# Decoder layer: modulated attention, gated linear recurrence, routed mixture of experts

A Trainium2 kernel in raw Bass, and a series of changes to it. Each change is traced through the code, then its result is given.

SP streams weight chunks through a 16-slot `ring`: 52 for the mixer, then 12 for each expert, four experts per loop turn. PE raises `chunk_used` once per chunk, on that chunk's last matmul, and `landed` tells PE that a chunk has arrived. Input projections alternate between PSUM banks 0 and 1, gates and weighted values use banks 2 and 3, and attention scores and probability transposes use banks 4 to 7. ACT moves the input projections, except V, out of PSUM and evaluates sigmoids, exponentials and roots, while DVE runs rope, softmax, the recurrence scan, gating and the expert picks. Every ordering between engines is a hand-written semaphore count, so the order of calls on each queue decides which counts can be reached.

## The inputs

The reference program's inputs, by name, type and shape:

~~~text
x: float32 [1, 256, 1024]
c: float32 [1, 1024]
positions: int32 [1, 256]
w_ada: float32 [1, 1024, 6144]
b_ada: float32 [1, 6144]
g_pre_mix: float32 [1, 1024]
g_post_mix: float32 [1, 1024]
w_in: float32 [1, 1024, 5632]
b_in: float32 [1, 5632]
sinks: float32 [1, 16]
conv_w: float32 [1, 4, 1024]
conv_b: float32 [1, 1024]
w_rg: float32 [1, 8, 128, 128]
b_rg: float32 [1, 1024]
w_ig: float32 [1, 8, 128, 128]
b_ig: float32 [1, 1024]
lru_a: float32 [1, 1024]
w_out: float32 [1, 1024, 1024]
b_out: float32 [1, 1024]
g_pre_ffn: float32 [1, 1024]
g_post_ffn: float32 [1, 1024]
w_router: float32 [1, 1024, 32]
b_router: float32 [1, 32]
w_e1: float32 [1, 32, 1024, 2048]
b_e1: float32 [1, 32, 2048]
w_e2: float32 [1, 32, 1024, 1024]
b_e2: float32 [1, 32, 1024]
~~~

## The kernel

This version passes the check below. Parts that the changes do not touch are left out, as marked.

~~~python
from contextlib import ExitStack
import numpy as np
import concourse.bass as bass
import concourse.mybir as mybir
F32 = mybir.dt.float32
BF16 = mybir.dt.bfloat16
I32 = mybir.dt.int32
U32 = mybir.dt.uint32
ALU = mybir.AluOpType
ACT = mybir.ActivationFunctionType
AX = mybir.AxisListType
P = 128
D = 1024
T = 256
TT = T // P
KT = D // P
HEADS, KV_HEADS, HEAD_DIM = 16, 4, 64
HALF = HEAD_DIM // 2
GROUP = HEADS // KV_HEADS
CONV = 4
EXPERTS, TOP_K = 32, 4
LIMIT, ALPHA = 7.0, 1.702
LRU_C = 8.0
EPS = 1e-6
ROPE_THETA = 10000.0
NEG = -1.0e30
GELU_A = 0.044715
GELU_B = 2.0 * float(np.sqrt(2.0 / np.pi))
BLOCK = 64
PASSES = T // BLOCK
# ... lines 31 to 33 left out
RING = 16
SLOT = 2048
PROJ_W = 256
N_ADA_A = KT
LX = [N_ADA_A + i for i in range(4)]
QC = [LX[-1] + 1 + i for i in range(4)]
KC = QC[-1] + 1
VC = KC + 1
GATES_A = VC + 1
LY_A = [GATES_A + 1, GATES_A + 2]
GATES_B = LY_A[-1] + 1
LY = [*LY_A, GATES_B + 1, GATES_B + 2]
GATES = (GATES_A, GATES_B)
GL = [LY[-1] + 1 + i for i in range(4)]
GA = [GL[-1] + 1 + i for i in range(4)]
ADA_B = [GA[-1] + 1 + i for i in range(2 * KT)]
WO = [ADA_B[-1] + 1 + i for i in range(4)]
MIXER_CHUNKS = WO[-1] + 1
E1_CHUNKS, E2_CHUNKS = KT, KT // 2
EXPERT_CHUNKS = E1_CHUNKS + E2_CHUNKS
UNROLL = 4
assert UNROLL * EXPERT_CHUNKS % RING == 0
TURNS = UNROLL * EXPERT_CHUNKS // RING
PROJ = [*LX, *QC, KC, VC, *LY, *GL, *GA]
R_C, R_GPRE, R_BADA, R_BIN, R_CONVW, R_CONVB, R_BRG, R_BIG, R_LRUA = 0, 8, 16, 32, 64, 96, 104, 112, 120
def layer(nc, a, out):
    with ExitStack() as ctx:
        def sb(name, shape, dt=F32):
            return ctx.enter_context(nc.sbuf_tensor(name, shape, dt))
        def sem(name):
            return ctx.enter_context(nc.semaphore(name))
        ps = ctx.enter_context(nc.psum_tensor("ps", [P, 8, 512], F32))
# ... lines 66 to 113 left out
        def v3(t, at, a_, b_):
            return t[:, at:at + a_ * b_].rearrange("p (a b) -> p a b", a=a_)
        def v4(t, at, a_, b_, c_):
            return t[:, at:at + a_ * b_ * c_].rearrange("p (a b c) -> p a b c", a=a_, b=b_)
# ... lines 118 to 194 left out
        def loads(n):
            return n // RING + 1 + sum(g <= n and g % RING == n % RING for g in GATES)
        def wait_chunk(eng, n):
            eng.wait_ge(landed[n % RING], 16 * loads(n))
        def wait_expert_chunk(eng, r, m, turn):
            n = MIXER_CHUNKS + r * EXPERT_CHUNKS + m
            eng.wait_ge(landed[n % RING], turn * (16 * TURNS) + 16 * loads(n))
        def expert_slot(r, m):
            return (MIXER_CHUNKS + r * EXPERT_CHUNKS + m) % RING
        def all_experts(eng, body, pool=None):
            groups = EXPERTS // UNROLL
            with eng.Fori(0, groups) as q:
                body(q, q, None)
# ... lines 208 to 218 left out
        def _(sp):
            def load(n, dst, src):
                if n >= RING:
                    sp.wait_ge(chunk_used, n - RING + 1)
                sp.dma_start(dst, src).then_inc(landed[n % RING], 16)
            w_ada = a["w_ada"][0].rearrange("(k p) n -> k p n", p=P)
# ... lines 225 to 227 left out
            starts = {**{n: LX0 + PROJ_W * i for i, n in enumerate(LX)},
                      **{n: Q0 + PROJ_W * i for i, n in enumerate(QC)}, KC: K0, VC: V0,
                      **{n: LY0 + PROJ_W * i for i, n in enumerate(LY)},
                      **{n: GA0 + PROJ_W * i for i, n in enumerate(GA)},
                      **{n: GL0 + PROJ_W * i for i, n in enumerate(GL)}}
            for n in range(LX[0], GA[-1] + 1):
                slot = ring[:, n % RING, :]
                if n in GATES:
# ... lines 236 to 249 left out
            w_e2 = a["w_e2"][0].rearrange("e (c k p) n -> e c p k n", k=2, p=P)
            def experts(turn, q, p):
                for r in range(UNROLL):
                    for m in range(EXPERT_CHUNKS):
                        n = MIXER_CHUNKS + r * EXPERT_CHUNKS + m
                        sp.wait_ge(chunk_used, turn * (UNROLL * EXPERT_CHUNKS) + (n - RING + 1))
                        slot = ring[:, n % RING, :]
                        if m < E1_CHUNKS:
                            src = w_e1[bass.ds(q * UNROLL + r, 1), m].rearrange("e p n -> (e p) n")
                        else:
                            slot = slot.rearrange("p (k n) -> p k n", k=2)
                            src = w_e2[bass.ds(q * UNROLL + r, 1), m - E1_CHUNKS].rearrange("e p k n -> (e p) k n")
                        sp.dma_start(slot, src).then_inc(landed[n % RING], 16)
            all_experts(sp, experts)
        @block.tensor
        def _(pe):
# ... lines 266 to 270 left out
            for k in range(N_ADA_A):
                wait_chunk(pe, k)
                for n in range(2 * KT):
                    mm = pe.matmul(ps[:, 0, n:n + 1], ring[:, k % RING, n * P:(n + 1) * P], silu_c[:, k:k + 1],
                                   start=(k == 0 and n == 0), stop=(k == KT - 1), skip_group_check=True)
                mm.then_inc(chunk_used, 1)
                if k in (1, 3):
                    t = k // 2
# ... lines 279 to 283 left out
            def proj_bank_free(j):
# ... lines 285 to 288 left out
                elif PROJ[j - 2] == VC:
                    pe.wait_ge(v_done, 1)
                elif PROJ[j - 2] in LY:
                    pe.wait_ge(ly_in, 2 * LY.index(PROJ[j - 2]) + 2)
                elif PROJ[j - 2] in GL + GA:
                    pe.wait_ge(gate_in, 2 * (GL + GA).index(PROJ[j - 2]) + 2)
                else:
                    pe.wait_ge(proj_read, j - 1)
            def project_tile(j, i):
                n = PROJ[j]
                w = ring[:, n % RING, :].rearrange("p (k n) -> p k n", k=KT)
                dst = ps[:, j % 2, i * T:(i + 1) * T]
                if i == 0:
                    proj_bank_free(j)
                    wait_chunk(pe, n)
                for k in range(KT):
                    if j == 0 and i == 0:
                        pe.wait_ge(h_dve if k < KT // 2 else h_act, k % (KT // 2) + 1)
                    if n == VC:
                        mm = pe.matmul(dst, h_t[:, k, i * P:(i + 1) * P], w[:, k, :], start=(k == 0), stop=(k == KT - 1))
                    else:
                        mm = pe.matmul(dst, w[:, k, i * P:(i + 1) * P], h_t[:, k, :], start=(k == 0), stop=(k == KT - 1))
                if i == 1:
                    mm.then_inc(chunk_used, 1)
            def gates(half):
                wait_chunk(pe, GATES[half])
                w = ring[:, GATES[half] % RING, 0:1024].rearrange("p (g n e) -> p g n e", g=2, n=4)
                for n in range(4 * half, 4 * half + 4):
                    pe.wait_ge(conv_done, n + 1)
                    if n >= 2:
                        pe.wait_ge(gates_read, n - 1)
                    for g in range(2):
                        mm = pe.matmul(ps[:, 2 + n % 2, g * T:(g + 1) * T], w[:, g, n % 4, :], xc[:, n, :],
                                       start=True, stop=True)
                    if n % 4 == 3:
                        mm.then_inc(chunk_used, 1)
                    else:
                        mm.then_inc(gates_ps, 1)
            for j in range(len(LX) + len(QC) + 2):
                project_tile(j, 0)
                project_tile(j, 1)
            gates(0)
            def scores(g):
                pe.wait_ge(rope_q, 5)
                pe.wait_ge(k_rep_done, 1)
                if g:
                    pe.wait_ge(prob_t_done, GROUP * g)
                for blk in range(2):
                    for h in range(GROUP):
                        half = slice(h % 2 * HEAD_DIM, (h % 2 + 1) * HEAD_DIM)
                        dst = ps[:, 4 + h, 0:P] if blk == 0 else ps[:, 4 + h, P:3 * P]
                        mm = pe.matmul(dst, q_r[half, 2 * g + h // 2, blk * P:(blk + 1) * P],
                                       k_rep[half, g, 0:(blk + 1) * P], start=True, stop=True,
                                       tile_position=(h % 2 * HEAD_DIM, 0))
                mm.then_inc(scores_ps, 1)
            def transposes(g):
                for h in range(GROUP):
                    pe.wait_ge(prob_done, GROUP * g + h + 1)
                    for b in range(3):
                        mm = pe.transpose(ps[:, 4 + h, b * P:(b + 1) * P], prob[:, h, b * P:(b + 1) * P], ident[:, :])
                    mm.then_inc(prob_t_ps, 1)
            def weighted_values(g):
                for h in range(GROUP):
                    tile_no = 2 * g + h // 2
                    pe.wait_ge(prob_t_done, GROUP * g + h + 1)
                    if h == 0:
                        pe.wait_ge(v_done, 1)
                        if g == 0:
                            pe.wait_ge(gates_read, KT)
                        else:
                            pe.wait_ge(attn_done, 2 * g)
                    at = (h % 2) * HEAD_DIM
                    v = v_sb[:, :, g * HEAD_DIM:(g + 1) * HEAD_DIM]
                    dst = ps[at:at + HEAD_DIM, 2 + tile_no % 2, :]
                    pe.matmul(dst[:, 0:P], v[:, 0], prob[:, h, 0:P], start=True, stop=True)
                    pe.matmul(dst[:, P:2 * P], v[:, 0], prob[:, h, P:2 * P], start=True, stop=False)
                    mm = pe.matmul(dst[:, P:2 * P], v[:, 1], prob[:, h, 2 * P:3 * P], start=False, stop=True)
                    mm.then_inc(pv_ps, 1)
            for u in range(len(LY) + len(GL) + len(GA)):
                if u == 2:
                    gates(1)
                if u % 2 and 3 <= u <= 9:
                    weighted_values((u - 3) // 2)
                if u % 2 and u <= 7:
                    scores((u - 1) // 2)
                project_tile(10 + u, 0)
                if u % 2 == 0 and 2 <= u <= 8:
                    transposes((u - 2) // 2)
                project_tile(10 + u, 1)
            for i, n in enumerate(ADA_B):
                half, k = divmod(i, KT)
                wait_chunk(pe, n)
                if i == 0:
                    pe.wait_ge(prob_t_done, HEADS)
                for c in range(4):
                    mm = pe.matmul(ps[32 * c:32 * (c + 1), 4 + half, :], silu_c[:, k:k + 1].broadcast_to([P, 32]),
                                   ring[:, n % RING, 512 * c:512 * (c + 1)], start=(k == 0), stop=(k == KT - 1),
                                   tile_position=(0, 32 * c))
                mm.then_inc(chunk_used, 1)
            pe.wait_ge(gate_in, 2 * KT)
            pe.wait_ge(attn_done, KT)
            for i, n in enumerate(WO):
                wait_chunk(pe, n)
                w = ring[:, n % RING, :].rearrange("p (k n) -> p k n", k=2)
                for k in (2 * i, 2 * i + 1):
                    pe.wait_ge(merged, k + 1)
                    for t in range(TT):
                        for c in range(2):
                            mm = pe.matmul(ps[:, 2 * t + c, :], attn[:, k, t * P:(t + 1) * P],
                                           w[:, k % 2, 512 * c:512 * (c + 1)], start=(k == 0), stop=(k == KT - 1))
                mm.then_inc(chunk_used, 1)
                pe.wait_ge(mod_row_done, 1)
                for b in (2 * i, 2 * i + 1):
# ... lines 402 to 441 left out
            pe.wait_ge(combined, 1)
            def experts(turn, q, p):
                for r in range(UNROLL):
                    done = turn * UNROLL + r
                    pe.wait_ge(picked, done + 1)
                    for k in range(KT):
                        for t in range(TT):
# ... lines 449 to 456 left out
                    for k in range(KT):
                        if k == 0:
                            pe.wait_ge(hsel_done, done + 1)
                        wait_expert_chunk(pe, r, k, turn)
                        w = ring[:, expert_slot(r, k), :]
                        for b in range(2):
                            for c in range(2):
                                mm = pe.matmul(ps[64 * c:64 * (c + 1), 4 + b, :], hsel[:, k, :],
                                               w[:, b * D + 512 * c:b * D + 512 * (c + 1)], start=False, stop=(k == KT - 1),
                                               tile_position=(0, 64 * c))
                        mm.then_inc(chunk_used, 1)
                    pe.wait_ge(act_done, done + 1)
                    for c in range(4):
                        mm = pe.transpose(ps[:, 6 + c // 2, c % 2 * P:(c % 2 + 1) * P], g_u[:, c * P:(c + 1) * P], ident[:, :])
                    mm.then_inc(act_t_ps, 1)
                    for t in range(TT):
                        mm = pe.transpose(ps[:, 4, t * P:(t + 1) * P], scat[:, t].rearrange("p a s -> p (a s)"), ident[:, :])
                    mm.then_inc(act_t_ps, 1)
                    pe.wait_ge(act_t_a, done + 1)
                    pe.wait_ge(act_t_d, done + 1)
                    for k in range(KT):
                        if k % 2 == 0:
                            wait_expert_chunk(pe, r, E1_CHUNKS + k // 2, turn)
                        w = ring[:, expert_slot(r, E1_CHUNKS + k // 2), :]
                        for c in range(2):
# ... lines 482 to 484 left out
                        if k % 2:
                            mm.then_inc(chunk_used, 1)
                    pe.wait_ge(scat_t_done, done + 1)
                    pe.wait_ge(o_done, done + 1)
                    for t in range(TT):
                        for c in range(2):
# ... lines 491 to 495 left out
        def _(dve):
            steps = [0]
            def step(ins):
                ins.then_inc(dve_step, 1)
                steps[0] += 1
                return steps[0]
            def then(n=None):
                dve.wait_ge(dve_step, steps[0] if n is None else n)
# ... lines 504 to 538 left out
            dve.tensor_scalar(red, red, 3.1415925, -3.1415925, ALU.min, ALU.max).then_inc(angle_done, 1)
            dve.wait_ge(chunk_used, N_ADA_A)
            step(dve.tensor_tensor(mod_a[:, :], ps[:, 0, 0:2 * KT], cols[:, R_BADA:R_BADA + 2 * KT], ALU.add))
            then()
# ... lines 543 to 576 left out
            def rope(c):
                raw = qk_raw[:, c % 2]
                dst = q_r[:, 2 * c:2 * c + 2, :] if c < 4 else k_r
                dve.wait_ge(proj_read, len(LX) + c + 1)
                dve.wait_ge(rope_done, 1)
                if c:
                    dve.wait_ge(rope_q, c)
                for quad in range(4):
                    other = quad ^ 1
# ... lines 586 to 589 left out
                then()
                dve.tensor_tensor(dst, dst, swap, ALU.add).then_inc(rope_q, 1)
            for c in range(4):
                conv(c)
            for c in range(5):
                rope(c)
            dve.wait_ge(rope_q, 5)
            for g in range(KV_HEADS):
                for half in range(2):
                    ins = dve.tensor_copy(k_rep[64 * half:64 * (half + 1), g, :], k_r[64 * (g % 2):64 * (g % 2 + 1), g // 2, :])
            ins.then_inc(k_rep_done, 1)
            dve.wait_ge(chunk_used, VC + 1)
            dve.tensor_tensor(v_sb[:, :, :], ps[:, 1, :].rearrange("p (t n) -> p t n", t=TT),
                              b_v[:, None, :].broadcast_to([P, TT, PROJ_W]), ALU.add).then_inc(v_done, 1)
            def lru_squares(b):
                for n in range(4):
                    dve.wait_ge(th_done, 4 * b + n + 1)
                    step(dve.tensor_tensor(lru_tmp[:, n % 2, :], g_a[:, n, :], g_a[:, n, :], ALU.mult))
                    then()
                    dve.scalar_tensor_tensor(g_r[:, n, :], lru_tmp[:, n % 2, :], 1.0, g_r[:, n, :], ALU.add,
                                             ALU.mult).then_inc(m2_done, 1)
            def lru_states(b):
                for n in range(4):
                    dve.wait_ge(mult_done, b + 1)
                    dve.wait_ge(ix_done, 4 * b + n + 1)
                    dve.tensor_tensor(g_i[:, n, :], g_i[:, n, :], g_r[:, n, :], ALU.mult).then_inc(u_done, 1)
                for n in range(4):
                    dve.wait_ge(u_done, 4 * b + n + 1)
                    dve.tensor_tensor_scan(xc[:, 4 * b + n, :], g_a[:, n, :], g_i[:, n, :], 0.0, ALU.mult,
                                           ALU.add).then_inc(state_done, 1)
            def softmax_max(g):
                dve.wait_ge(scores_ps, g + 1)
                if g:
                    dve.wait_ge(pv_ps, GROUP * g)
                for h in range(GROUP):
                    dve.tensor_tensor_reduce(prob[:, h, 0:P], ps[:, 4 + h, 0:P], mask[:, 1, :], 1.0, NEG, ALU.add, ALU.max,
                                             smax[:, h, 0:1])
                    ins = dve.tensor_tensor_reduce(prob[:, h, P:3 * P], ps[:, 4 + h, P:3 * P],
                                                   mask[:, :, :].rearrange("p a b -> p (a b)"), 1.0, NEG,
                                                   ALU.add, ALU.max, smax[:, h, 1:2])
                step(ins)
                then()
                step(dve.tensor_scalar(smax[:, :, :], smax[:, :, :], -HEAD_DIM ** -0.5, None, ALU.mult))
                then()
                sink = sinks[:, GROUP * g:GROUP * (g + 1), None].broadcast_to([P, GROUP, 2])
                nsink = neg_sinks[:, GROUP * g:GROUP * (g + 1), None].broadcast_to([P, GROUP, 2])
                step(dve.tensor_tensor(smax[:, :, :], smax[:, :, :], nsink, ALU.min))
                then()
                dve.tensor_tensor(snk[:, :, :], smax[:, :, :], sink, ALU.add).then_inc(smax_done, 1)
            def softmax_scale(g):
                dve.wait_ge(exp_done, g + 1)
                step(dve.tensor_tensor(ssum[:, :, :], ssum[:, :, :], snk[:, :, :], ALU.add))
                then()
                step(dve.reciprocal(ssum[:, :, :], ssum[:, :, :]))
                then()
                for h in range(GROUP):
                    dve.tensor_scalar(prob[:, h, 0:P], prob[:, h, 0:P], ssum[:, h, 0:1], None, ALU.mult)
                    dve.tensor_scalar(prob[:, h, P:3 * P], prob[:, h, P:3 * P], ssum[:, h, 1:2], None,
                                      ALU.mult).then_inc(prob_done, 1)
            def attn_out(g):
                for m in range(2 * g, 2 * g + 2):
                    dve.wait_ge(pv_ps, 2 * m + 2)
                    dve.wait_ge(lg_done, m + 1)
                    dve.tensor_copy(attn[:, m, :], ps[:, 2 + m % 2, 0:T]).then_inc(attn_done, 1)
            def gelu_in(n):
                i = n % 2
                dve.wait_ge(ly_in, n + 1)
                step(dve.tensor_scalar(ly2[:, i, :], ly2[:, i, :], GELU_A, 1.0, ALU.mult, ALU.add))
                then()
                dve.tensor_tensor(ly2[:, i, :], ly2[:, i, :], ly[:, i, :], ALU.mult).then_inc(z_done, 1)
            def gelu_out(n):
                dve.wait_ge(zsig_done, n + 1)
                dve.tensor_tensor(attn[:, n, :], ly[:, n % 2, :], sg[:, n % 2, :], ALU.mult).then_inc(gelu_done, 1)
            def state_gelu(n):
                dve.wait_ge(state_done, n + 1)
                dve.wait_ge(gelu_done, n + 1)
                dve.tensor_tensor(xc[:, n, :], xc[:, n, :], attn[:, n, :], ALU.mult).then_inc(lg_done, 1)
            def gate_lru(n):
                dve.wait_ge(gate_in, n + 1)
                dve.wait_ge(lg_done, n + 1)
                dve.tensor_tensor(xc[:, n, :], gate[:, n % 2, :], xc[:, n, :], ALU.mult).then_inc(gate_used, 1)
            def gate_attn(n):
                dve.wait_ge(gate_in, KT + n + 1)
                dve.wait_ge(attn_done, n + 1)
                dve.tensor_tensor(attn[:, n, :], gate[:, n % 2, :], attn[:, n, :], ALU.mult).then_inc(gate_used, 1)
                dve.wait_ge(gate_used, KT + n + 1)
                dve.tensor_tensor(attn[:, n, :], attn[:, n, :], xc[:, n, :], ALU.add).then_inc(merged, 1)
            lru_squares(0)
            gelu_in(0)
            lru_states(0)
            gelu_out(0)
            gelu_in(1)
            gelu_out(1)
            state_gelu(0)
            state_gelu(1)
            softmax_max(0)
            softmax_scale(0)
            for n in (2, 3):
                gelu_in(n)
                gelu_out(n)
                state_gelu(n)
            gelu_in(4)
            gelu_out(4)
            lru_squares(1)
            gelu_in(5)
            gelu_out(5)
            attn_out(0)
            softmax_max(1)
            lru_states(1)
            softmax_scale(1)
            for n in (6, 7):
                gelu_in(n)
                gelu_out(n)
            for n in range(4, 8):
                state_gelu(n)
            gate_lru(0)
            gate_lru(1)
            for g in (2, 3):
                attn_out(g - 1)
                softmax_max(g)
                softmax_scale(g)
                for n in range(4 * g - 6, 4 * g - 2):
                    if n < KT:
                        gate_lru(n)
            gate_attn(0)
            gate_attn(1)
            attn_out(3)
            for n in range(2, KT):
                gate_attn(n)
            dve.wait_ge(late_loaded, 16 * 11)
            for half in range(2):
                dve.wait_ge(chunk_used, ADA_B[KT * half + KT - 1] + 1)
                step(dve.tensor_tensor(mod_row[:, half, :], ps[:, 4 + half, :], bada_row[:, half, :], ALU.add))
                then()
                if half:
                    step(dve.tensor_scalar(mod_row[:, half, :], mod_row[:, half, :], plus1[:, 0:1], None, ALU.add))
                    then()
                ins = dve.tensor_tensor(mod_row[:, half, :], mod_row[:, half, :], gain_row[:, half, :], ALU.mult)
            ins.then_inc(mod_row_done, 1)
            bc = [g1_bc, sh2_bc, a2_bc, g2_bc]
            for b in range(8):
                dve.wait_ge(bc_ps, b + 1)
                dve.tensor_copy(bc[b // 2][:, (b % 2) * 512:(b % 2 + 1) * 512], ps[:, 6 + b % 2, :]).then_inc(bc_done, 1)
            dve.wait_ge(chunk_used, WO[-1] + 1)
            for t in range(TT):
                dve.tensor_tensor(y_sb[:, t, :], ps[:, 2 * t:2 * t + 2, :].rearrange("p a b -> p (a b)"), b_out,
# ... lines 736 to 785 left out
            dve.wait_ge(rank_ps, 1)
            step(dve.reduce_max(passes_f[:, 0:1], ps[:, 2, 2 * EXPERTS:3 * EXPERTS], axis=AX.X))
            step(dve.scalar_tensor_tensor(rank[:, :, :], ps[:, 2, 0:2 * EXPERTS].rearrange("p (t e) -> p t e", t=TT), 1.0,
                                          hit[:, :, :], ALU.add, ALU.mult))
            then()
            step(dve.tensor_scalar(rank[:, :, :], rank[:, :, :], 1.0, None, ALU.subtract))
            for i in range(1, PASSES):
                step(dve.tensor_scalar(passes_f[:, i:i + 1], passes_f[:, 0:1], float(i * BLOCK), None, ALU.is_gt))
            then()
            step(dve.tensor_tensor(passes_f[:, 1:2], passes_f[:, 1:2], passes_f[:, 2:3], ALU.add))
            then()
            dve.wait_ge(route_t_ps, 1)
            dve.tensor_copy(route_wt[:, :], ps[0:EXPERTS, 4, 0:T]).then_inc(route_t_done, 1)
            dve.tensor_tensor(more_i[:, :], passes_f[:, 1:2], passes_f[:, 3:4], ALU.add).then_inc(rank_done, 1)
            def experts(turn, q, p):
                for r in range(UNROLL):
                    done = turn * UNROLL + r
                    e = q * UNROLL + r
                    dve.wait_ge(chunk_used, turn * (UNROLL * EXPERT_CHUNKS) + (MIXER_CHUNKS + r * EXPERT_CHUNKS - E2_CHUNKS + 1))
                    if p is not None and r == 0:
                        dve.wait_ge(rank_done, p + 2)
                    for t in range(TT):
                        dve.tensor_scalar(pick[:, t, :], slot_no[:, 0, :], rank[:, t, bass.ds(e, 1)], None, ALU.is_equal)
                        dve.tensor_scalar(scat[:, t].rearrange("p a s -> p (a s)"), slot_no[:, :, :].rearrange("p a s -> p (a s)"),
                                          rank[:, t, bass.ds(e, 1)], route_w[:, t, bass.ds(e, 1)], ALU.is_equal, ALU.mult)
                    dve.tensor_scalar(bias_pick[:, :], ones[0:EXPERTS, 0:BLOCK], ident[0:EXPERTS, bass.ds(e, 1)], None,
                                      ALU.mult).then_inc(picked, 1)
                    dve.wait_ge(gathered, done + 1)
                    dve.tensor_copy(hsel[:, :, :], ps[:, 7, :].rearrange("p (k s) -> p k s", k=KT)).then_inc(hsel_done, 1)
                    dve.wait_ge(chunk_used, turn * (UNROLL * EXPERT_CHUNKS) + MIXER_CHUNKS + r * EXPERT_CHUNKS + E1_CHUNKS)
                    dve.tensor_scalar(g_c, ps[:, 4, :], LIMIT, None, ALU.min).then_inc(g_done, 1)
                    dve.tensor_scalar(u_c, ps[:, 5, :], LIMIT, -LIMIT, ALU.min, ALU.max).then_inc(g_done, 1)
                    dve.wait_ge(g_done, done * 3 + 2)
                    dve.scalar_tensor_tensor(u_c, u_c, 1.0, g_c, ALU.add, ALU.mult).then_inc(g_done, 1)
                    dve.wait_ge(sig_done, done + 1)
                    dve.wait_ge(g_done, done * 3 + 3)
                    dve.tensor_tensor(g_u, u_c, s_g, ALU.mult).then_inc(act_done, 1)
                    dve.wait_ge(act_t_ps, done * 2 + 1)
                    dve.tensor_copy(act_t[:, 0:2].rearrange("p a b c -> p (a b c)"), ps[:, 6, 0:T]).then_inc(act_t_d, 1)
                    dve.wait_ge(chunk_used, turn * (UNROLL * EXPERT_CHUNKS) + MIXER_CHUNKS + (r + 1) * EXPERT_CHUNKS)
                    dve.tensor_copy(o_sb, ps[:, 6, :]).then_inc(o_done, 1)
            def next_pass(p):
                dve.wait_ge(picked, (p + 1) * EXPERTS)
                dve.tensor_scalar(rank[:, :, :], rank[:, :, :], float(BLOCK), None, ALU.subtract).then_inc(rank_done, 1)
# ... lines 830 to 840 left out
        def _(act):
            def load(dst, src, s):
                act.dma_start(dst, src).then_inc(s, 16)
            def rows_of(name):
                return a[name].rearrange("l (r p) -> (l r) p", p=P)
# ... lines 846 to 883 left out
            def bias_in(base, n):
                at = R_BIN + (base - LX0) // P + n
                return cols[:, at:at + 1]
            for c in range(4):
                act.wait_ge(chunk_used, LX[c] + 1)
                for i in range(2):
                    ins = act.activation(lx[:, 2 * c + i, CONV - 1:], ps[:, c % 2, i * T:(i + 1) * T], ACT.Identity,
                                         bias=bias_in(LX0, 2 * c + i))
                ins.then_inc(proj_read, 1)
            for c in range(5):
                act.wait_ge(chunk_used, (QC[c] if c < 4 else KC) + 1)
                if c >= 2:
                    act.wait_ge(rope_q, c - 1)
                for i in range(2):
                    ins = act.activation(qk_raw[:, c % 2, i, :], ps[:, c % 2, i * T:(i + 1) * T], ACT.Identity,
                                         bias=cols_qk[:, 2 * c + i:2 * c + i + 1])
                ins.then_inc(proj_read, 1)
            def gate_sigmoids(b):
                for n in range(4 * b, 4 * b + 4):
                    if n % 4 == 3:
                        act.wait_ge(chunk_used, GATES[b] + 1)
                    else:
                        act.wait_ge(gates_ps, 3 * b + n % 4 + 1)
                    if n == 4:
                        act.wait_ge(state_done, 4)
                    act.activation(g_r[:, n % 4, :], ps[:, 2 + n % 2, 0:T], ACT.Sigmoid, bias=cols[:, R_BRG + n:R_BRG + n + 1])
                    act.activation(g_i[:, n % 4, :], ps[:, 2 + n % 2, T:2 * T], ACT.Sigmoid,
                                   bias=cols[:, R_BIG + n:R_BIG + n + 1]).then_inc(gates_read, 1)
            def gate_powers(b):
                act.wait_ge(decay_done, 1)
                for n in range(4 * b, 4 * b + 4):
                    act.wait_ge(gates_read, n + 1)
                    act.activation(g_a[:, n % 4, :], g_r[:, n % 4, :], ACT.Exp, scale=decay[:, 0, n:n + 1]).then_inc(a_done, 1)
                for n in range(4 * b, 4 * b + 4):
                    act.wait_ge(a_done, n + 1)
                    act.activation(g_r[:, n % 4, :], g_r[:, n % 4, :], ACT.Tanh, scale=decay[:, 1, n:n + 1]).then_inc(th_done, 1)
            def gate_roots(b):
                act.wait_ge(m2_done, 4 * b + 4)
                act.activation(z_gate[:, 0:1024], z_gate[:, 0:1024], ACT.Sqrt).then_inc(mult_done, 1)
            def exps(g):
                act.wait_ge(smax_done, g + 1)
                for h in range(GROUP):
                    for b, sl in ((0, slice(0, P)), (1, slice(P, 3 * P))):
                        act.activation(prob[:, h, sl], prob[:, h, sl], ACT.Exp, bias=smax[:, h, b:b + 1],
                                       scale=HEAD_DIM ** -0.5, accum_out=ssum[:, h, b:b + 1])
                act.activation(snk[:, :, :], snk[:, :, :], ACT.Exp).then_inc(exp_done, 1)
            def prob_t(g):
                for h in range(GROUP):
                    act.wait_ge(prob_t_ps, GROUP * g + h + 1)
                    act.activation(prob[:, h, :], ps[:, 4 + h, 0:3 * P], ACT.Copy).then_inc(prob_t_done, 1)
            def read_ly(n):
                i = n % 2
                j = PROJ.index(LY[n // 2])
                if i == 0:
                    act.wait_ge(chunk_used, LY[n // 2] + 1)
                if n == 0:
                    act.wait_ge(rope_q, 5)
                if n >= 2:
                    act.wait_ge(gelu_done, n - 1)
                src = ps[:, j % 2, i * T:(i + 1) * T]
                act.activation(ly[:, i, :], src, ACT.Identity, bias=bias_in(LY0, n))
                act.activation(ly2[:, i, :], src, ACT.Square, bias=bias_in(LY0, n)).then_inc(ly_in, 1)
            def gelu_sig(n):
                act.wait_ge(z_done, n + 1)
                act.activation(sg[:, n % 2, :], ly2[:, n % 2, :], ACT.Sigmoid, scale=GELU_B).then_inc(zsig_done, 1)
            def read_gate(n):
                base, m = (GL0, n) if n < KT else (GA0, n - KT)
                chunk = (GL if n < KT else GA)[m // 2]
                i = n % 2
                if i == 0:
                    act.wait_ge(chunk_used, chunk + 1)
                if n >= 2:
                    act.wait_ge(gate_used, n - 1)
                act.activation(gate[:, i, :], ps[:, PROJ.index(chunk) % 2, i * T:(i + 1) * T], ACT.Sigmoid,
                               bias=bias_in(base, m)).then_inc(gate_in, 1)
            gate_sigmoids(0)
            gate_powers(0)
            read_ly(0)
            gate_roots(0)
            gelu_sig(0)
            read_ly(1)
            gelu_sig(1)
            exps(0)
            for n in (2, 3):
                read_ly(n)
                gelu_sig(n)
            gate_sigmoids(1)
            prob_t(0)
            read_ly(4)
            gelu_sig(4)
            gate_powers(1)
            read_ly(5)
            gelu_sig(5)
            gate_roots(1)
            exps(1)
            for n in (6, 7):
                read_ly(n)
                gelu_sig(n)
            prob_t(1)
            read_gate(0)
            read_gate(1)
            exps(2)
            act.wait_ge(state_done, KT)
            load(x1, a["x"][0].rearrange("(t p) d -> p t d", p=P), x_again)
            load(b_out, a["b_out"][0:1, :].broadcast_to([P, D]), late_loaded)
            act.wait_ge(gelu_done, KT)
            for quad in range(4):
                src = a["b_ada"][0:1, 2 * D:6 * D].rearrange("l (h c n) -> l h c n", h=2, c=4)[:, :, quad, :]
                load(bada_row[32 * quad:32 * quad + 1, :, :], src, late_loaded)
            read_gate(2)
            read_gate(3)
            prob_t(2)
            read_gate(4)
            read_gate(5)
            exps(3)
            read_gate(6)
            read_gate(7)
            prob_t(3)
            for n in range(8, 2 * KT):
                read_gate(n)
            act.wait_ge(late_set, 1)
            for half, quad, name, part in ((0, 0, "g_post_mix", 0), (0, 1, "g_post_mix", 1), (1, 0, "g_pre_ffn", 0),
                                           (1, 1, "g_pre_ffn", 1), (1, 2, "g_post_ffn", 0), (1, 3, "g_post_ffn", 1)):
                load(gain_row[32 * quad:32 * quad + 1, half, :], a[name][0:1, 512 * part:512 * (part + 1)], late_loaded)
            for t in range(TT):
                act.wait_ge(y_done, t + 1)
                act.activation(junk, y_sb[:, t, :], ACT.Square, accum_out=stats[:, t:t + 1]).then_inc(act_step, 1)
                act.wait_ge(act_step, 3 + t)
                act.activation(stats[:, t:t + 1], stats[:, t:t + 1], ACT.Sqrt, bias=eps[:, 0:1], scale=1.0 / D).then_inc(y_sq, 1)
            for t in range(TT):
                act.wait_ge(x1_done, t + 1)
                act.activation(junk, x1[:, t, :], ACT.Square, accum_out=stats[:, 4 + t:5 + t]).then_inc(act_step, 1)
                act.wait_ge(act_step, 5 + t)
                act.activation(stats[:, 4 + t:5 + t], stats[:, 4 + t:5 + t], ACT.Sqrt, bias=eps[:, 0:1],
                               scale=1.0 / D).then_inc(x1_sq, 1)
            load(b_e1[0:EXPERTS, :], a["b_e1"][0], moe_loaded)
            act.wait_ge(bc_done, 8)
# ... lines 1021 to 1025 left out
            for t in range(TT):
                act.wait_ge(top_done, t + 1)
                act.activation(top_w[:, t, 0:TOP_K], top8[:, t, 0:TOP_K], ACT.Exp, bias=top_w[:, t, 4:5],
                               accum_out=top_w[:, t, 6:7]).then_inc(topexp_done, 1)
            def experts(turn, q, p):
                for r in range(UNROLL):
                    done = turn * UNROLL + r
                    act.wait_ge(g_done, done * 3 + 1)
                    act.activation(s_g, g_c, ACT.Sigmoid, scale=ALPHA).then_inc(sig_done, 1)
                    act.wait_ge(act_t_ps, done * 2 + 1)
                    act.activation(act_t[:, 2:4].rearrange("p a b c -> p (a b c)"), ps[:, 7, 0:T], ACT.Copy).then_inc(act_t_a, 1)
                    act.wait_ge(act_t_ps, done * 2 + 2)
                    act.activation(scat_t[:, :, :], ps[:, 4, 0:T].rearrange("p (t s) -> p t s", t=TT), ACT.Copy).then_inc(scat_t_done, 1)
            more = all_experts(act, experts)
# ... lines 1040 to 1080 left out
_INS = ["x", "c", "positions", "w_ada", "b_ada", "g_pre_mix", "g_post_mix", "w_in", "b_in", "sinks", "conv_w", "conv_b",
        "w_rg", "b_rg", "w_ig", "b_ig", "lru_a", "w_out", "b_out", "g_pre_ffn", "g_post_ffn", "w_router", "b_router",
        "w_e1", "b_e1", "w_e2", "b_e2"]
def kernel(**inputs):
# ... lines 1085 to 1091 left out
    arrays["in_inv_freq"] = np.tile(freqs.astype(np.float32), P // HALF).reshape(P, 1)
    for name, v in arrays.items():
        aps[name[3:]] = nc.dram_tensor(name, v.shape, mybir.dt.from_np(v.dtype), kind="ExternalInput").ap()
    out = nc.dram_tensor("out_0", (1, T, D), F32, kind="ExternalOutput").ap()
# ... lines 1096 to 1099 left out
~~~

## The check

Each version is built for the chip and then run in the instruction-level simulator with its race detector on. The run must end, and the outputs must be finite and agree with the reference within bounds. A version can fail by a data race (a PSUM bank conflict among them), a semaphore race, a deadlock, NaN or inf, wrong values, a read of memory that it has not written, or a refusal by the build. The simulator fills memory that was never written with NaN and refuses most reads of bytes that still belong to an earlier tile.

## Change 1, to the kernel above

This one passes the check and is taken as given; some later changes start from it.

~~~diff
--- before.py
+++ after.py
@@ -364,17 +364,16 @@
                     pe.matmul(dst[:, P:2 * P], v[:, 0], prob[:, h, P:2 * P], start=True, stop=False)
                     mm = pe.matmul(dst[:, P:2 * P], v[:, 1], prob[:, h, 2 * P:3 * P], start=False, stop=True)
                     mm.then_inc(pv_ps, 1)
-            for u in range(len(LY) + len(GL) + len(GA)):
-                if u == 2:
+            for s in range(2 * (len(LY) + len(GL) + len(GA))):
+                if s == 4:
                     gates(1)
-                if u % 2 and 3 <= u <= 9:
-                    weighted_values((u - 3) // 2)
-                if u % 2 and u <= 7:
-                    scores((u - 1) // 2)
-                project_tile(10 + u, 0)
-                if u % 2 == 0 and 2 <= u <= 8:
-                    transposes((u - 2) // 2)
-                project_tile(10 + u, 1)
+                if s % 4 == 1 and 5 <= s <= 17:
+                    weighted_values(s // 4 - 1)
+                if s % 4 == 1 and s <= 13:
+                    scores(s // 4)
+                project_tile(10 + s // 2, s % 2)
+                if s % 4 == 0 and 4 <= s <= 16:
+                    transposes(s // 4 - 1)
             for i, n in enumerate(ADA_B):
                 half, k = divmod(i, KT)
                 wait_chunk(pe, n)
@@ -936,8 +935,6 @@
                 j = PROJ.index(LY[n // 2])
                 if i == 0:
                     act.wait_ge(chunk_used, LY[n // 2] + 1)
-                if n == 0:
-                    act.wait_ge(rope_q, 5)
                 if n >= 2:
                     act.wait_ge(gelu_done, n - 1)
                 src = ps[:, j % 2, i * T:(i + 1) * T]
~~~

## Change 2, on top of change 1

~~~diff
--- before.py
+++ after.py
@@ -679,14 +679,16 @@
             gelu_out(0)
             gelu_in(1)
             gelu_out(1)
+            softmax_max(0)
             state_gelu(0)
             state_gelu(1)
-            softmax_max(0)
+            gelu_in(2)
+            gelu_out(2)
+            state_gelu(2)
             softmax_scale(0)
-            for n in (2, 3):
-                gelu_in(n)
-                gelu_out(n)
-                state_gelu(n)
+            gelu_in(3)
+            gelu_out(3)
+            state_gelu(3)
             gelu_in(4)
             gelu_out(4)
             lru_squares(1)
@@ -695,25 +697,30 @@
             attn_out(0)
             softmax_max(1)
             lru_states(1)
+            gelu_in(6)
+            gelu_out(6)
+            gelu_in(7)
+            gelu_out(7)
             softmax_scale(1)
-            for n in (6, 7):
-                gelu_in(n)
-                gelu_out(n)
             for n in range(4, 8):
                 state_gelu(n)
             gate_lru(0)
             gate_lru(1)
-            for g in (2, 3):
-                attn_out(g - 1)
-                softmax_max(g)
-                softmax_scale(g)
-                for n in range(4 * g - 6, 4 * g - 2):
-                    if n < KT:
-                        gate_lru(n)
+            attn_out(1)
+            softmax_max(2)
+            gate_lru(2)
+            gate_lru(3)
+            softmax_scale(2)
+            gate_lru(4)
+            gate_lru(5)
+            attn_out(2)
+            softmax_max(3)
+            gate_lru(6)
+            gate_lru(7)
+            softmax_scale(3)
             gate_attn(0)
-            gate_attn(1)
             attn_out(3)
-            for n in range(2, KT):
+            for n in range(1, KT):
                 gate_attn(n)
             dve.wait_ge(late_loaded, 16 * 11)
             for half in range(2):
@@ -800,7 +807,9 @@
                 for r in range(UNROLL):
                     done = turn * UNROLL + r
                     e = q * UNROLL + r
-                    dve.wait_ge(chunk_used, turn * (UNROLL * EXPERT_CHUNKS) + (MIXER_CHUNKS + r * EXPERT_CHUNKS - E2_CHUNKS + 1))
+                    dve.wait_ge(act_t_ps, done * 2)
+                    if r == 0:
+                        dve.wait_ge(chunk_used, turn * (UNROLL * EXPERT_CHUNKS) + MIXER_CHUNKS)
                     if p is not None and r == 0:
                         dve.wait_ge(rank_done, p + 2)
                     for t in range(TT):
@@ -960,24 +969,26 @@
             gelu_sig(0)
             read_ly(1)
             gelu_sig(1)
+            read_ly(2)
             exps(0)
-            for n in (2, 3):
-                read_ly(n)
-                gelu_sig(n)
+            gelu_sig(2)
+            read_ly(3)
+            gelu_sig(3)
             gate_sigmoids(1)
-            prob_t(0)
             read_ly(4)
             gelu_sig(4)
+            prob_t(0)
             gate_powers(1)
             read_ly(5)
             gelu_sig(5)
             gate_roots(1)
             exps(1)
-            for n in (6, 7):
-                read_ly(n)
-                gelu_sig(n)
+            read_ly(6)
+            gelu_sig(6)
+            read_ly(7)
+            gelu_sig(7)
+            read_gate(0)
             prob_t(1)
-            read_gate(0)
             read_gate(1)
             exps(2)
             act.wait_ge(state_done, KT)
@@ -987,16 +998,15 @@
             for quad in range(4):
                 src = a["b_ada"][0:1, 2 * D:6 * D].rearrange("l (h c n) -> l h c n", h=2, c=4)[:, :, quad, :]
                 load(bada_row[32 * quad:32 * quad + 1, :, :], src, late_loaded)
-            read_gate(2)
-            read_gate(3)
+            for n in (2, 3, 4):
+                read_gate(n)
             prob_t(2)
-            read_gate(4)
             read_gate(5)
             exps(3)
-            read_gate(6)
-            read_gate(7)
+            for n in (6, 7, 8):
+                read_gate(n)
             prob_t(3)
-            for n in range(8, 2 * KT):
+            for n in range(9, 2 * KT):
                 read_gate(n)
             act.wait_ge(late_set, 1)
             for half, quad, name, part in ((0, 0, "g_post_mix", 0), (0, 1, "g_post_mix", 1), (1, 0, "g_pre_ffn", 0),
~~~

The change reorders softmax, gelu and gate work on the vector and scalar engines, and replaces the `chunk_used` wait before each expert's picks. Two things are to be checked: whether every `read_ly` or `read_gate` now ahead of a `prob_t(g)` waits on a `chunk_used` count reached before `weighted_values(g)`, and whether `act_t_ps` at `done * 2` covers all earlier reads of `pick`, `scat` and `bias_pick`.

In the version it starts from, PE runs `weighted_values(0)` at `s` = 5, ahead of `project_tile(12, 1)`. `PROJ[12]` is chunk 22, so `chunk_used` reaches 23 only on that call's last matmul. On ACT, `prob_t(0)` now follows `read_ly(4)` and `gelu_sig(4)`, and `read_ly(4)` waits for `LY[2] + 1` = 23.

The circle closes there. ACT holds at `chunk_used` >= 23. PE has finished `gates(1)`, count 22, and `transposes(0)`, and holds in `weighted_values(0)` at `prob_t_done` >= 1. That increment belongs to `prob_t(0)`, behind ACT's wait. DVE stops in `gelu_in(4)` at `ly_in` >= 5. `read_gate(0)`, `read_gate(4)` and `read_gate(8)`, moved ahead of `prob_t(1)`, `prob_t(2)` and `prob_t(3)`, await 25, 27 and 29 and build the same circle, but ACT never gets that far.

The picks are not at fault. Before each expert after the first, DVE has already waited for all 12 of the previous expert's chunks, and PE issues the `scat` transposes, with the second `act_t_ps` increment, ahead of its E2 matmuls. The machine stops long before any expert.

Verdict: it deadlocks.

Result: the version deadlocked.

~~~text
DeadlockException: Deadlock detected!
simulate(): machine quiescent with 18 timeline(s) still parked — deadlock:
  core 0 I-117: parked on SemWait { wait: SyncWait { sync_type: semaphore, id: 116, ant_name: Some("chunk_used"), wait_mode: sem_ge_imm, wait_value: Some(23), wait_reg: None }, receive_overhead_ns: 0 }
  core 0 I-1427: parked on SemWait { wait: SyncWait { sync_type: semaphore, id: 167, ant_name: Some("prob_t_done"), wait_mode: sem_ge_imm, wait_value: Some(1), wait_reg: None }, receive_overhead_ns: 12 }
  core 0 I-3074: parked on SemWait { wait: SyncWait { sync_type: semaphore, id: 170, ant_name: Some("ly_in"), wait_mode: sem_ge_imm, wait_value: Some(5), wait_reg: None }, receive_overhead_ns: 7 }
[cut]
~~~

## Change 3, to the kernel above

~~~diff
--- before.py
+++ after.py
@@ -801,7 +801,9 @@
                 for r in range(UNROLL):
                     done = turn * UNROLL + r
                     e = q * UNROLL + r
-                    dve.wait_ge(chunk_used, turn * (UNROLL * EXPERT_CHUNKS) + (MIXER_CHUNKS + r * EXPERT_CHUNKS - E2_CHUNKS + 1))
+                    dve.wait_ge(act_t_ps, done * 2)
+                    if r == 0:
+                        dve.wait_ge(chunk_used, turn * (UNROLL * EXPERT_CHUNKS) + MIXER_CHUNKS)
                     if p is not None and r == 0:
                         dve.wait_ge(rank_done, p + 2)
                     for t in range(TT):
@@ -963,14 +965,15 @@
             gelu_sig(0)
             read_ly(1)
             gelu_sig(1)
+            read_ly(2)
             exps(0)
-            for n in (2, 3):
-                read_ly(n)
-                gelu_sig(n)
+            gelu_sig(2)
+            read_ly(3)
+            gelu_sig(3)
             gate_sigmoids(1)
-            prob_t(0)
             read_ly(4)
             gelu_sig(4)
+            prob_t(0)
             gate_powers(1)
             read_ly(5)
             gelu_sig(5)
~~~

The change moves `read_ly(2)` ahead of `exps(0)` and `prob_t(0)` behind `gelu_sig(4)`, and replaces the `chunk_used` wait before each expert's picks. Two things are to be checked: whether `act_t_ps` at `done * 2` covers all earlier reads of `pick`, `scat` and `bias_pick`, and whether the `chunk_used` count that `read_ly(4)` awaits is reached without `prob_t_done` from `prob_t(0)`.

Two `act_t_ps` increments belong to each expert, and the second is on the last transpose that reads `scat`. PE queues it behind all work between `picked` and `act_done`, and the Trainium skill, page "TensorE: Matmul & The Clock Gate", states that matmuls complete in program order. The removed count was 49 + 12r plus 48 per turn. Before overwriting `pick`, `scat` and `bias_pick`, DVE has already passed 52 + 12r plus 48 per turn, at the previous expert's `o_sb` copy or at `WO[-1] + 1`. The reads stay covered.

`read_ly(4)` waits for `LY[2] + 1` = 23, raised by `project_tile(12, 1)` at `u` = 2. Ahead of it PE runs `gates(1)`, which needs `gates_read` up to 6 from `gate_sigmoids(1)`, earlier on ACT. Then `project_tile(12, 0)` needs `ly_in` >= 2, and `transposes(0)` needs `prob_done` up to 4 from `softmax_scale(0)`, which needs `exps(0)`. The first `prob_t_done` wait is in `weighted_values(0)` at `u` = 3. On DVE, `gelu_out(2)` and `gelu_in(4)`, which `read_ly(4)` and `gelu_sig(4)` need, stand ahead of `lru_squares(1)`, the first call there that needs ACT work behind `prob_t(0)`.

`read_ly(2)`, now ahead of `exps(0)`, awaits count 21 from `u` = 1 and `gelu_done` >= 1, both reachable without `exps(0)`.

Verdict: it passes the check.

Result: the version passed the check.

## Change 4, on top of change 1

~~~diff
--- before.py
+++ after.py
@@ -679,14 +679,16 @@
             gelu_out(0)
             gelu_in(1)
             gelu_out(1)
+            softmax_max(0)
             state_gelu(0)
             state_gelu(1)
-            softmax_max(0)
+            gelu_in(2)
+            gelu_out(2)
+            state_gelu(2)
             softmax_scale(0)
-            for n in (2, 3):
-                gelu_in(n)
-                gelu_out(n)
-                state_gelu(n)
+            gelu_in(3)
+            gelu_out(3)
+            state_gelu(3)
             gelu_in(4)
             gelu_out(4)
             lru_squares(1)
@@ -695,10 +697,11 @@
             attn_out(0)
             softmax_max(1)
             lru_states(1)
+            gelu_in(6)
+            gelu_out(6)
+            gelu_in(7)
+            gelu_out(7)
             softmax_scale(1)
-            for n in (6, 7):
-                gelu_in(n)
-                gelu_out(n)
             for n in range(4, 8):
                 state_gelu(n)
             gate_lru(0)
@@ -935,6 +938,8 @@
                 j = PROJ.index(LY[n // 2])
                 if i == 0:
                     act.wait_ge(chunk_used, LY[n // 2] + 1)
+                if n == 0:
+                    act.wait_ge(rope_q, 5)
                 if n >= 2:
                     act.wait_ge(gelu_done, n - 1)
                 src = ps[:, j % 2, i * T:(i + 1) * T]
@@ -973,11 +978,12 @@
             gelu_sig(5)
             gate_roots(1)
             exps(1)
-            for n in (6, 7):
-                read_ly(n)
-                gelu_sig(n)
+            read_ly(6)
+            gelu_sig(6)
+            read_ly(7)
+            gelu_sig(7)
+            read_gate(0)
             prob_t(1)
-            read_gate(0)
             read_gate(1)
             exps(2)
             act.wait_ge(state_done, KT)
~~~

The change interleaves the vector engine's gelu and softmax steps differently, restores the `rope_q` wait in `read_ly`, and moves `read_gate(0)` ahead of `prob_t(1)`. Two things are to be checked: whether `gelu_in(6)` through `gelu_out(7)` can finish before `softmax_scale(1)` runs, and whether the `chunk_used` count that `read_gate(0)` awaits is reached without `prob_t_done` from `prob_t(1)`.

`gelu_in(6)` and `gelu_in(7)` need `ly_in` 7 and 8. ACT reaches `read_ly(6)` after `exps(1)`, whose `smax_done` comes from `softmax_max(1)`, earlier on DVE. The `chunk_used` count it awaits, 24, comes at `s` = 7 in the version it starts from, behind `weighted_values(0)`, which `prob_t(0)` serves. ACT then runs `gelu_sig(6)`, `read_ly(7)` and `gelu_sig(7)`, so `gelu_out(7)` finishes and `softmax_scale(1)` follows. This place holds.

`read_gate(0)` takes `GL[0]` = 24 and waits for `chunk_used` >= 25. Chunk 24 is `PROJ[14]`, and its increment is on the last matmul of `project_tile(14, 1)` at `s` = 9. In that step `weighted_values(1)` comes first, and its opening wait is `prob_t_done` >= 5. `prob_t(0)` supplies four; the fifth belongs to `prob_t(1)`.

ACT now has `prob_t(1)` behind `read_gate(0)`. ACT holds for count 25 with the counter at 24, PE holds for the fifth `prob_t_done` ahead of the matmul that would raise it, and neither can move. DVE runs on to `gate_lru(0)` and stops at `gate_in` >= 1, which the held `read_gate(0)` would be the first to raise.

Verdict: it deadlocks.

Result: the version deadlocked.

~~~text
DeadlockException: Deadlock detected!
simulate(): machine quiescent with 18 timeline(s) still parked — deadlock:
  core 0 I-121: parked on SemWait { wait: SyncWait { sync_type: semaphore, id: 116, ant_name: Some("chunk_used"), wait_mode: sem_ge_imm, wait_value: Some(25), wait_reg: None }, receive_overhead_ns: 0 }
  core 0 I-1508: parked on SemWait { wait: SyncWait { sync_type: semaphore, id: 167, ant_name: Some("prob_t_done"), wait_mode: sem_ge_imm, wait_value: Some(5), wait_reg: None }, receive_overhead_ns: 12 }
  core 0 I-3181: parked on SemWait { wait: SyncWait { sync_type: semaphore, id: 175, ant_name: Some("gate_in"), wait_mode: sem_ge_imm, wait_value: Some(1), wait_reg: None }, receive_overhead_ns: 11 }
[cut]
~~~
